# A change to a kernel

A Trainium2 kernel in Tile. Each change is traced through the code before it is run; then its result is given, and at the end why.

## The inputs

From the reference program:

~~~python
D_MODEL = 1024
BATCH = 1
SEQ = 1024
DEPTH = 2
HEAD_DIM = 64
N_A_LAYERS = DEPTH // 2
N_B_LAYERS = DEPTH - N_A_LAYERS
MEM_LEN = 256
MEM_HEADS = 4
MEM_W = MEM_HEADS * HEAD_DIM
CONV_W = D_MODEL - MEM_W
CONV_K = 31
NSA_HEADS = (D_MODEL - MEM_W) // HEAD_DIM
NSA_W = NSA_HEADS * HEAD_DIM
NSA_KV_GROUPS = 2
HEADS_PER_GROUP = NSA_HEADS // NSA_KV_GROUPS
CMP_L = 32
CMP_STRIDE = 16
CMP_HID = 256
SEL_L = 64
N_SEL = 16
WIN = 512
Q_BLOCK = 128
D_FF = 4 * D_MODEL
KV_W = 6 * NSA_KV_GROUPS * HEAD_DIM
A_IN_W = 2 * CONV_W + MEM_W
B_IN_W = NSA_W + MEM_W + 3 * NSA_HEADS
kernel_name = 'yoco_conformer_nsa_hybrid'
_drawn_inputs = setup_inputs
def setup_inputs(seed: int = 0) -> dict:
    key = jax.random.key(seed)
    ks = iter(jax.random.split(key, 32))
    def w(shape, fan_in):
        return jax.random.normal(next(ks), shape, jnp.float32) * fan_in ** -0.5
    def gain(shape):
        return 1.0 + 0.1 * jax.random.normal(next(ks), shape, jnp.float32)
    def bias(shape):
        return 0.01 * jax.random.normal(next(ks), shape, jnp.float32)
    return {
        'x': jax.random.normal(next(ks), (BATCH, SEQ, D_MODEL), jnp.float32),
        'mem': jax.random.normal(next(ks), (BATCH, MEM_LEN, D_MODEL), jnp.float32),
        'norm_mix_g': gain((DEPTH, D_MODEL)),
        'norm_mlp_g': gain((DEPTH, D_MODEL)),
        'mem_norm_g': gain((D_MODEL,)),
        'w_mem_kv': w((DEPTH, D_MODEL, 2 * MEM_W), D_MODEL),
        'mem_q_norm_g': gain((DEPTH, HEAD_DIM)),
        'mem_k_norm_g': gain((DEPTH, HEAD_DIM)),
        'w_out': w((DEPTH, D_MODEL, D_MODEL), D_MODEL),
        'w_mlp_in': w((DEPTH, D_MODEL, D_FF), D_MODEL),
        'w_mlp_out': w((DEPTH, D_FF, D_MODEL), D_FF),
        'a_w_in': w((N_A_LAYERS, D_MODEL, A_IN_W), D_MODEL),
        'a_b_glu': bias((N_A_LAYERS, 2 * CONV_W)),
        'a_dw': w((N_A_LAYERS, CONV_K, CONV_W), CONV_K),
        'a_dw_b': bias((N_A_LAYERS, CONV_W)),
        'a_ln_g': gain((N_A_LAYERS, CONV_W)),
        'a_ln_b': bias((N_A_LAYERS, CONV_W)),
        'b_w_in': w((N_B_LAYERS, D_MODEL, B_IN_W), D_MODEL),
        'b_gate_b': bias((N_B_LAYERS, 3 * NSA_HEADS)),
        'b_q_norm_g': gain((N_B_LAYERS, HEAD_DIM)),
        'kv_norm_g': gain((D_MODEL,)),
        'w_kv': w((D_MODEL, KV_W), D_MODEL),
        'k_norm_g': gain((3, HEAD_DIM)),
        'cmp_pe_k': 0.1 * jax.random.normal(next(ks), (CMP_L, HEAD_DIM), jnp.float32),
        'cmp_pe_v': 0.1 * jax.random.normal(next(ks), (CMP_L, HEAD_DIM), jnp.float32),
        'cmp_w1_k': w((CMP_L * HEAD_DIM, CMP_HID), CMP_L * HEAD_DIM),
        'cmp_w2_k': w((CMP_HID, HEAD_DIM), CMP_HID),
        'cmp_w1_v': w((CMP_L * HEAD_DIM, CMP_HID), CMP_L * HEAD_DIM),
        'cmp_w2_v': w((CMP_HID, HEAD_DIM), CMP_HID),
    }
def setup_inputs(seed=0):
    import zlib
    import numpy as np
    out = dict(_drawn_inputs(seed))
    spreads = {}
    factors = {'mem_norm_g': 6.467,
     'mem_q_norm_g': 8.0,
     'mem_k_norm_g': 8.0,
     'a_b_glu': 8.0,
     'a_dw_b': 5.399,
     'a_ln_b': 8.0,
     'b_gate_b': 28.633,
     'b_q_norm_g': 8.0,
     'kv_norm_g': 3.464,
     'k_norm_g': 8.0,
     'cmp_pe_k': 8.0,
     'cmp_pe_v': 3.608}
    for name, (base, spread) in spreads.items():
        noise = np.random.default_rng([zlib.crc32(name.encode()), seed]).standard_normal(out[name].shape)
        drawn = base * np.exp(spread * noise) if base else spread * noise
        out[name] = __import__('jax').numpy.asarray(drawn.astype(out[name].dtype))
    for name, factor in factors.items():
        out[name] = (out[name] * factor).astype(out[name].dtype)
    return out
~~~

## The kernel

This version passes the check below. Parts that the changes do not touch are left out, as marked.

~~~python
import heapq
from contextlib import ExitStack
import concourse.bass as bass
import concourse.tile as tile
from concourse import mybir
from concourse.masks import make_identity
F32 = mybir.dt.float32
F32R = mybir.dt.float32r
I32 = mybir.dt.int32
AF = mybir.ActivationFunctionType
ALU = mybir.AluOpType
AX = mybir.AxisListType
MIXORD1 = (0, 1, 2, 3, 6, 7, 4, 5)
NHID = 6
# ... lines 15 to 20 stand in the diff
MIXORD0 = (0, 1, 2, 3, 4, 5, 6, 7)
SUBP = (0, 2)
ORDER = "B0A1M0B1A2A3B2A4B3A5B4B5F0M1Z0G0N1"
MQB, HELD = 2, 2
HOP, MEMHOP, AHEAD = 1, 3, 192
MB = (1, 3, 4, 6, 8, 9)
P = 128
KT = 8
HF = 512
NEG = -1e30
C_MIX0, C_MIX1, C_MLP0, C_MLP1, C_KV, C_MEM = 0, 8, 16, 24, 32, 40
C_BGLU, C_LNG, C_LNB, C_PEK, C_PEV, C_DWB = 48, 60, 66, 72, 88, 104
NCOLS = 110
R_MK, R_KN, R_GB = 0, 128, 320
NROWS, NQ = 356, 192
class K:
    def __init__(self):
        self.now = 0.0
        self.queue = []
        self.seq = 0
        self.running = False
    def pe(self, ns):
        self.now += ns
        if not self.running:
            self.run(self.now)
    def run(self, until):
        self.running = True
        while self.queue and self.queue[0][0] <= until:
            t, _, gen = heapq.heappop(self.queue)
            self.now = max(self.now, t)
            wait = next(gen, None)
            if wait is not None:
                self.start(gen, wait)
        self.running = False
    def start(self, gen, wait=0.0):
        self.seq += 1
        heapq.heappush(self.queue, (self.now + wait, self.seq, gen))
    def flush(self):
        self.run(float("inf"))
def mm3(k, ps, terms):
    nc = k.nc
    n = len(terms)
    for i, (lh, ll, rh, rl) in enumerate(terms):
        nc.tensor.matmul(ps, lhsT=lh, rhs=rh, start=(i == 0), stop=False)
        nc.tensor.matmul(ps, lhsT=lh, rhs=rl, start=False, stop=False)
        nc.tensor.matmul(ps, lhsT=ll, rhs=rh, start=False, stop=(i == n - 1))
    return 3 * n * ps.shape[-1] / 2.4
# ... lines 68 to 76 left out
def weight(k, src, scales=None, pool=None, raw=None):
    nc = k.nc
    n = src.shape[-1]
# ... lines 80 to 94 left out
def weights(k, src, n, pool=None):
    out = []
    for a in range(0, src.shape[-1], 512):
        hl = weight(k, src[:, a:min(a + 512, src.shape[-1])], pool=pool)
        out += [hl[:, :, j:j + n] for j in range(0, hl.shape[-1], n)]
    return out
def sq_add(k, acc, xk, first, eng=None):
# ... lines 102 to 104 left out
    else:
        sq = k.tmp.tile([P, HF], F32, tag="sq", name="sq", bufs=2)
        nc.scalar.activation(sq, xk, AF.Square)
        (eng or nc.gpsimd).tensor_tensor(acc, acc, sq, op=ALU.add)
def col_stats(k, parts, n, eps, ps=None):
# ... lines 110 to 112 left out
    for i, a in enumerate(parts):
        for j in range(4):
            nc.tensor.matmul(ps[:, j:j + 1], lhsT=a[:, j * P:(j + 1) * P], rhs=k.ones[:, 0:1],
                             start=(i == 0 and j == 0), stop=(i == len(parts) - 1 and j == 3))
    r = k.tmp.tile([P, 4], F32, tag="nr", name="nr", bufs=2)
# ... lines 118 to 127 left out
def norm_steps(k, act, x, parts, gcol, lo=None):
    nc = k.nc
    d = col_stats(k, parts, 1024, 1e-6)
    yield 5000
    r = col_bcast(k, d)
    for kt in range(KT):
        h = k.tmp.tile([P, HF], F32, tag="sq", name="h", bufs=2)
# ... lines 135 to 140 left out
def head_norm(k, pool, dst, src, nh, grow, eng=None):
    nc = k.nc
    n = src.shape[0]
# ... lines 144 to 146 left out
    nc.vector.tensor_reduce(m, sq.rearrange("p (h d) -> p h d", d=64), axis=AX.X, op=ALU.add)
# ... lines 148 to 150 left out
    d3 = dst.rearrange("p (h d) -> p h d", d=64)
    g3 = grow if len(grow.shape) == 3 else grow[:, None, :].to_broadcast([n, nh, 64])
    nc.vector.tensor_mul(d3, s3, r[:, :, None].to_broadcast([n, nh, 64]))
    (eng or nc.vector).tensor_tensor(d3, d3, g3, op=ALU.mult)
def key_stack(k, pool, kn, nh):
    n = kn.shape[0]
# ... lines 157 to 159 left out
def put_keys(k, khl, dst):
    nc = k.nc
    n, nh = khl.shape[0], khl.shape[1]
# ... lines 163 to 165 left out
    nc.scalar.activation(dst, ps, AF.Copy)
# ... lines 167 to 178 left out
def mem_kv(k, mp, zp, kv0, kv1, kvd, room):
    nc = k.nc
    mh = []
    for i in range(2):
        raw = mp.tile([P, 1024], F32, tag="mraw", name="mraw", bufs=2)
        nc.sync.dma_start(raw, k.i["memT"][i])
        for j in range(2):
            t = k.hid.tile([P, 2, 2, 256], F32R, tag="hid", name="mh", bufs=4)
            for kk in range(2):
# ... lines 188 to 193 left out
                mh.append(t[:, :, kk])
    raws = []
    for i in range(4):
        raws.append(room(i))
        nc.sync.dma_start(raws[i], k.i["w_mem_kv"][0, i])
    yield
    ms, rm, t2 = (zp.tile([P, 2], F32, name=n) for n in ("ms", "rm", "t2"))
# ... lines 201 to 213 left out
    def put(l, tt, ps, KS, V):
        kv = zp.tile([P, HF], F32, tag="kv", name="kv", bufs=2)
        nc.scalar.activation(kv, ps, AF.Copy, scale=rm[:, tt:tt + 1])
        split(nc, V[:, tt, :, 0:64], V[:, tt, :, 64:128], kv[:, 256:].rearrange("p (h d) -> p h d", d=64))
        kn = zp.tile([P, 256], F32, tag="kn", name="kn", bufs=1)
        head_norm(k, zp, kn, kv[:, :256], 4, k.rows[:, R_MK + 64 * l:R_MK + 64 * l + 64])
        khl = key_stack(k, zp, kn, 4)
# ... lines 221 to 236 left out
    nc.sync.dma_start(kvd[:, 0:1024], KS.rearrange("p h t -> p (h t)").bitcast(F32))
    nc.sync.dma_start(kvd[:, 1024:2048], V.rearrange("p t h d -> p (t h d)").bitcast(F32))
    yield
def mem_queries(k, pool, h, mq):
# ... lines 241 to 248 left out
    queries(k, pool, [(slice(2 * b, 2 * b + 2), pss[b]) for b in range(2)], by_pair(mq), k.mqg[:, 0])
def mem_attention(k, mp, q, kv, bufs, dst, tag):
    nc = k.nc
    KS, V = kv
# ... lines 253 to 255 left out
    def values(h, cp, pt):
# ... lines 257 to 259 left out
                nc.tensor.transpose(T[:, kt, c], pt[:, c, kt * P:(kt + 1) * P], k.ident)
        PT = []
        for kt in range(2):
            PT.append(mp.tile([P, 2, 256], F32R, tag="acc", name="PT", bufs=b3))
            split(nc, PT[kt][:, 0], PT[kt][:, 1], T[:, kt].rearrange("p c t -> p (c t)"))
        k.pe(430)
        yield 1300
        O = bank("ps_o")[:, :256]
        for kt in range(2):
            nc.tensor.matmul(O, lhsT=V[:, kt, h], rhs=PT[kt][:, 0], start=(kt == 0), stop=False)
            nc.tensor.matmul(O, lhsT=V[:, kt, h], rhs=PT[kt][:, 1], start=False, stop=(kt == 1))
        ev = mp.tile([64, 2, 256], F32, tag="sq", name="ev", bufs=2)
        nc.scalar.activation(ev[:, 0], O[64:128], AF.Copy)
        nc.vector.tensor_add(ev[:, 1], O[0:64], ev[:, 0])
        nc.sync.dma_start(dst(h, cp), ev[:, 1])
        k.pe(430)
    for cp in range(2):
        for h in range(4):
            Q = query_stack(k, mp, bank("ps_q"), q[:, cp, h], "sq", b1)
            k.pe(214)
            yield 1200
            S = bank("ps_s").rearrange("p (c m) -> p c m", c=2)
            for c in range(2):
                for x in range(2):
                    nc.tensor.matmul(S[:, c], lhsT=Q[:, x, c * P:(c + 1) * P], rhs=KS[:, h], start=(x == 0), stop=(x == 1))
            nm = mp.tile([P, 2], F32, tag="nm2", name="nm", bufs=2)
            ls = mp.tile([P, 2], F32, tag="ls2", name="ls", bufs=2)
            nc.vector.tensor_reduce(nm, S, axis=AX.X, op=ALU.max, negate=True)
            pt = mp.tile([P, 2, 256], F32, tag="a", name="pt", bufs=b2)
            for c in range(2):
                nc.scalar.activation(pt[:, c], S[:, c], AF.Exp, bias=nm[:, c:c + 1], accum_out=ls[:, c:c + 1])
            nc.vector.reciprocal(ls, ls)
            if NRM == 0:
                nc.gpsimd.tensor_tensor(pt, pt, ls[:, :, None].to_broadcast([P, 2, 256]), op=ALU.mult)
            for c in range(2):
                if NRM == 1:
                    nc.scalar.activation(pt[:, c], pt[:, c], AF.Copy, scale=ls[:, c:c + 1])
                if NRM == 2:
                    nc.vector.tensor_scalar(pt[:, c], pt[:, c], ls[:, c:c + 1], None, op0=ALU.mult)
            k.pe(430)
# ... lines 300 to 305 stand in the diff
            raw = act[kt][:, 1].bitcast(F32)
        else:
            raw = pool.tile([P, HF], F32, tag=tag, name="mix", bufs=bufs)
        k.nc.sync.dma_start(raw, src[:, kt])
        split(k.nc, act[kt][:, 0], act[kt][:, 1], raw)
def w_out(k, l, mix, x, resid, order, between=None):
    nc = k.nc
    acc = []
    parts = ((order[:6],), (order[6:],)) if between else ((order[:4], order[4:]),)
    for part in parts:
        if between and part == parts[1]:
            between()
# ... lines 318 to 324 stand in the diff
                    rs.append(x[o + i])
                ps.append(k.psum.tile([P, HF], F32, tag=k.tag, name="ps_wo", bufs=k.nps))
            for kts in part:
                lo = min(kts)
                w = [weights(k, k.i["w_out"][l, o + i][:, P * lo:P * (lo + len(kts))], P) for i in range(WG)]
                for kt in kts:
                    for i in range(WG):
                        wh, wl = (w[i][kt - lo][:, x] for x in range(2))
                        nc.tensor.matmul(ps[i], lhsT=wh, rhs=mix[kt][:, 0], start=kt == part[0][0], stop=False)
                        nc.tensor.matmul(ps[i], lhsT=wh, rhs=mix[kt][:, 1], start=False, stop=False)
                        nc.tensor.matmul(ps[i], lhsT=wl, rhs=mix[kt][:, 0], start=False, stop=kt == part[-1][-1])
            for i in range(WG):
                nc.vector.tensor_add(x[o + i], ps[i], rs[i])
                if part == parts[-1]:
                    if not acc:
                        acc.append(k.tmp.tile([P, HF], F32, tag="acc", name="acc", bufs=2))
                    sq_add(k, acc[0], x[o + i], o + i == 0, nc.vector if o + i > 5 else None)
                    if between:
                        w_scale(k, l, mix[order[o + i]], x[o + i], o + i)
            k.pe(3 * sum(map(len, part)) * WG * HF / 2.4)
    if not between:
        for o in range(KT):
            w_scale(k, l, mix[order[o]], x[o], o)
    return inv_rms(k, acc[0])
def w_scale(k, l, a, x, o):
    nc = k.nc
    g = k.cols[:, (C_MLP0, C_MLP1)[l] + o:][:, 0:1]
    nc.scalar.activation(a[:, 0], x, AF.Copy, scale=g)
    nc.vector.scalar_tensor_tensor(a[:, 1], x, g, a[:, 0].bitcast(F32), op0=ALU.mult, op1=ALU.subtract)
def inv_rms(k, acc):
    ps = k.psum.tile([P, HF], F32, tag=k.tag, name="ps_n", bufs=k.nps)
    d = col_stats(k, [acc], 1024, 1e-6, ps)
    yield None
    r = k.rpool.tile([P, HF], F32, tag="diag", name="r", bufs=1)
    k.nc.scalar.activation(r, col_bcast(k, d, ps), AF.Copy)
    yield r
def mlp(k, l, x, act, rms, after, order, held=0):
    nc = k.nc
    h = [act[kt] for kt in order]
    NC = 16
    marks, r = [], []
    def proj_in(c):
        hs = []
        both = c == 0 and k.nps == 4
        for js in ((0, 1),) if both else ((0,), (1,)):
# ... lines 370 to 383 left out
            for p_ in ps:
                hs.append(k.hid.tile([P, 2, HF], F32R, tag="hid", name="hid", bufs=4))
                a = k.tmp.tile([P, HF], F32, tag="a", name="a", bufs=2)
# ... lines 387 to 390 left out
        marks.append((m, k.last_lo))
# ... lines 392 to 410 left out
class Feed:
    def __init__(self, k, steps, total, weight):
        self.tc, self.steps, self.total, self.weight, self.done, self.at = k.tc, steps, total, weight, 0, 0
    def __call__(self, mark, w):
        self.at += w
        with self.tc.issue_after(mark.ins):
# ... lines 417 to 420 left out
def hidden(k, l, c, j, act, order, r, rms, dst, done):
# ... lines 422 to 437 left out
    a = dst()
# ... lines 439 to 443 left out
class Seven:
    G = 2
    def __init__(self, k, l, x, act, orders, p1, more, slot, hd, cut):
        self.k, self.l, self.x, self.act, self.orders = k, l, x, act, orders
        self.p1, self.more, self.slot, self.hd, self.cut = p1, more, slot, hd, cut
        self.count, self.r, self.marks, self.ring, self.first = 0, ([], []), [], {"b": 0, "w": 0}, True
    def wout(self, c, j, oh):
        return self.k.i["w_mlp_out"][self.l, 2 * c + j][:, oh * 512:oh * 512 + 512]
    def leaf(self):
        self.count += 1
        n = self.count % NHID
        p, b = (self.k.hid, 4) if n < 4 else (self.more, NHID - 4)
        return p.tile([P, 2, HF], F32R, tag="hid", name="leaf", bufs=b)
    def tile(self, c, j, hf, rms, hs):
        k, nc = self.k, self.k.nc
        def done(a):
            if c in self.cut:
                nc.sync.dma_start(self.hd[c, j], a)
            hs.append(self.leaf())
            _, m = split(nc, hs[-1][:, 0], hs[-1][:, 1], a)
            self.marks.append((m, k.last_lo))
        return hidden(k, self.l, c, j, self.act[hf], self.orders[hf], self.r[hf], rms,
                      lambda: k.tmp.tile([P, HF], F32, tag="a", name="a", bufs=2), done)
# ... lines 467 to 475 left out
    def outs(self, cs, hf, hs, after=None):
# ... lines 477 to 496 left out
    def plain(self, groups, hf, rms, after=None):
# ... lines 498 to 508 left out
    def pairs(self, cs, rms):
        k = self.k
        out = []
        for c in cs:
# ... lines 513 to 516 left out
            out.append(t)
        return out
    def late(self, pool, psum, cs, b2, chains, after, sizes, kept=None):
        k, nc, x, slot = self.k, self.k.nc, self.x, self.slot
        add, sub = ALU.add, ALU.subtract
        def tile(tag):
            return pool.tile([P, HF], F32, tag=tag, name=tag, bufs=sizes[tag])
        ops = []
        for c, t in zip(cs, b2):
# ... lines 526 to 545 left out
            ops.append({6: (a11, t2), 7: (a21, b12), 4: (a22, b21), 5: (s1, b11), 3: (a12, b22)})
        for chain in chains:
            ps = [psum.tile([P, HF], F32, tag="mm", name="ps_mo", bufs=6) for _ in range(4)]
            for z, (p, hf, o) in enumerate(chain):
                ws, bs = [], []
                for op in ops:
                    ws.append(slot(self.ring["w"] % 4, [P, 2, HF], F32R, "wl"))
                    self.ring["w"] += 1
                    split(nc, ws[-1][:, 0], ws[-1][:, 1], op[p][0], nc.gpsimd)
                    bs.append(self.leaf())
# ... lines 556 to 559 left out
                        for q, (u, v) in enumerate(((0, 0), (0, 1), (1, 0))):
                            nc.tensor.matmul(ps[i], lhsT=ws[y][:, u, m], rhs=bs[y][:, v], start=z + y + q == 0,
                                             stop=y == self.G - 1 and q == 2, skip_group_check=z > 0)
                    nc.vector.tensor_add(x[hf][o + i], x[hf][o + i], ps[i])
                    if after:
                        after(p, i)
                k.pe(12 * self.G * HF / 2.4)
    def add_p1(self, i):
        for hf, o in ((0, i), (0, i + 4), (1, i), (1, i + 4)):
            self.k.nc.gpsimd.tensor_tensor(self.x[hf][o], self.x[hf][o], self.p1[i], op=ALU.add)
    def lates(self, pool, psum, groups, rms, chains, after, sizes, kept=None):
        cur = self.pairs(groups[0], rms)
        for g, cs in enumerate(groups):
            last = g + 1 == len(groups)
            nxt = None if last else self.pairs(groups[g + 1], rms)
            self.late(pool, psum, cs, cur, chains, after if last else None, sizes, kept)
            if 0 < g < 5:
                self.add_p1(g - 1)
            cur = nxt
CHAINS = (((6, 1, 0), (7, 1, 4), (4, 0, 4)), ((5, 1, 4), (3, 1, 0)))
def conv(k, i, v, taps, out, csum, pool, nd):
    nc = k.nc
    more = None
    acc = k.psum.tile([P, HF], F32, tag="ca", name="ca", bufs=1)
    for lag in range(31):
        src, w = v[:, 32 - lag:32 - lag + HF], taps[:, i, lag:lag + 1]
        if lag == 0:
            nc.vector.tensor_scalar(acc, src, w, k.cols[:, C_DWB + i:C_DWB + i + 1], op0=ALU.mult, op1=ALU.add)
        elif lag < nd:
            nc.vector.scalar_tensor_tensor(out if lag == 30 else acc, src, w, acc, op0=ALU.mult, op1=ALU.add)
        elif lag == nd:
            more = pool.tile([P, HF], F32, tag="cmore", name="cmore", bufs=1)
            nc.scalar.activation(more, src, AF.Copy, scale=w)
        else:
            pr = pool.tile([P, HF], F32, tag="cprod", name="cprod", bufs=2)
            nc.scalar.activation(pr, src, AF.Copy, scale=w)
            nc.gpsimd.tensor_tensor(more, more, pr, op=ALU.add)
    if more is not None:
        nc.vector.tensor_add(out, acc, more)
    if i == 0:
# ... lines 600 to 613 stand in the diff
            for part in range(2):
                ps = k.psum.tile([P, HF], F32, tag="s", name="ps_a", bufs=3)
                k.pe(mm3(k, ps, [(w[part][kt][:, 0], w[part][kt][:, 1], h[hf][kt][:, 0], h[hf][kt][:, 1]) for kt in range(KT)]))
                nc.scalar.activation((a, ps)[part], ps, (AF.Identity, AF.Tanh)[part],
                                     bias=k.bgh[:, 6 * part + i:6 * part + i + 1], scale=0.5)
            nc.vector.scalar_tensor_tensor(v, ps, 1.0, a, op0=ALU.add, op1=ALU.mult)
        def first(i, pr):
            ws[i] = [weights(k, k.i["a_w"][part * 6 + i], P, pr if part and i else None) for part in range(2)]
            vA = ep.tile([P, 32 + HF], F32, tag="vA", name="vA", bufs=3)
            nc.gpsimd.memset(vA[:, 0:32], 0.0)
            half(i, 0, ws[i], vA[:, 32:])
            return vA
        ws = {}
        with tc.tile_pool(name="xfront", bufs=1, side="right") as xp:
            def load(hf):
                x, acc = [], [xp.tile([P, HF], F32, tag="facc", name="facc", bufs=4) for _ in range(2)]
                for kt in range(KT):
                    x.append(xp.tile([P, HF], F32, tag="x", name="x", bufs=15))
                    nc.sync.dma_start(x[kt], k.i["x"][hf, :, kt])
                    if kt < 2:
                        nc.scalar.activation(acc[kt], x[kt], AF.Square)
                        continue
                    sq = xp.tile([P, HF], F32, tag="fsq", name="fsq", bufs=2)
                    nc.scalar.activation(sq, x[kt], AF.Square)
                    j = 1 if kt in (3, 6) else 0
                    (nc.gpsimd if j else nc.vector).tensor_tensor(acc[j], acc[j], sq, op=ALU.add)
                return norm_steps(k, h[hf], x, acc, C_MIX0, lo=nc.gpsimd)
            na = load(0)
            mkv = mem_kv(k, xp, zp, kv, lambda: (mqp.tile([P, 4, 256], F32R, tag="mq0", name="KS1", bufs=2),
                                                 mqp.tile([P, 2, 4, P], F32R, tag="mq0", name="V1", bufs=2)), kvd, room)
            next(mkv)
            next(na)
            nc.sync.dma_start(k.rows, k.i["rows"][:, NQ:].to_broadcast([P, NROWS]))
            qg = k.mqg.rearrange("p l d -> p (l d)")
            nc.sync.dma_start(qg, k.i["rows"][:, :NQ].to_broadcast([P, NQ]))
            nc.vector.tensor_scalar(qg, qg, 0.125, None, op0=ALU.mult)
            next(na, None)
            next(mkv)
            h[1].extend(act_b())
            vA0 = first(0, None)
            nb = load(1)
            next(nb)
            next(nb, None)
            next(mkv)
            k.flush()
        vB, cvs, csum, taps = later()
        pr = left.enter_context(tc.tile_pool(name="pair", bufs=1, side="right"))
        nc.sync.dma_start(taps, k.i["taps"].rearrange("p (i l) -> p i l", i=6))
        def taps_of(i, vA):
            nc.gpsimd.tensor_copy(vB[i][:, 0:32], vA[:, HF:])
            conv(k, i, vA, taps, cvs[i], csum, ep, NDVE)
        k.lo_eng = nc.gpsimd
        taps_of(0, vA0)
        for what, i in zip(ORDER[::2], map(int, ORDER[1::2])):
            if what == "F":
                last = finish(cvs, csum)
                with tc.high_priority():
                    next(last)
            elif what == "G":
                with tc.high_priority():
                    marks = next(last)
            elif what == "N":
                with ExitStack() as after:
                    for m in marks:
                        after.enter_context(tc.issue_after(m.ins))
                    next(mqs, None)
                nc.sync.dma_start(m0d[:, 0:1024], mq.rearrange("p a h f -> p (a h f)"))
            elif what == "M":
                mq = mqp.tile([P, 2, 4, P], F32, tag="mq", name="mq0", bufs=1 + (MQB == 2))
                mqs = mem_queries(k, pr, h[i], mq)
                next(mqs)
# ... lines 685 to 695 stand in the diff
                half(i, 1, ws[i], vB[i][:, 32:])
        k.flush()
def mem_dst(mixd, hf):
    return lambda h, cp: mixd[hf, (h % 2) * 64:(h % 2) * 64 + 64, 6 + h // 2, cp * 256:cp * 256 + 256]
def conv_norm(k, mix, cvs, csum, early, order):
    nc = k.nc
    ps = k.psum.tile([P, HF], F32, tag=k.tag, name="ps_mu", bufs=k.nps)
    for n, t in enumerate((csum, cvs[5])):
        nc.tensor.matmul(ps, lhsT=k.ones, rhs=t, start=n == 0, stop=n == 1)
    acc = k.psum.tile([P, HF], F32, tag="ca", name="csq", bufs=1)
    for n, i in enumerate(order):
        c = cvs[i]
        nc.vector.scalar_tensor_tensor(c, ps, -1.0 / 768, c, op0=ALU.mult, op1=ALU.add)
        if n == 0:
            mark = nc.scalar.activation(acc, c, AF.Square)
            continue
        t = k.tmp.tile([P, HF], F32, tag="a", name="csq", bufs=2)
        mark = nc.scalar.activation(t, c, AF.Square)
        nc.vector.tensor_add(csum if n == 5 else acc, acc, t)
    d = col_stats(k, [csum], 768, 1e-5)
    r = col_bcast(k, d)
    k.marks = [mark] if early else []
    yield
    for n, i in enumerate(order):
        c, g, b = cvs[i], k.lngh[:, i:i + 1], k.lnbh[:, i:i + 1]
        nc.vector.scalar_tensor_tensor(c, r, g, c, op0=ALU.mult, op1=ALU.mult)
        z = k.tmp.tile([P, HF], F32, tag="sq", name="z", bufs=2)
        if ZP:
            nc.gpsimd.tensor_scalar(z, c, b, None, op0=ALU.add)
        else:
            nc.scalar.activation(z, c, AF.Identity, bias=b)
        t = k.tmp.tile([P, HF], F32, tag="a", name="t", bufs=2)
        nc.scalar.activation(t, c, AF.Tanh, bias=b)
        nc.vector.scalar_tensor_tensor(t, t, 1.0, z, op0=ALU.add, op1=ALU.mult)
        a, b = split(nc, mix[i][:, 0], mix[i][:, 1], t, nc.gpsimd if n in LOP else None)
        k.marks += [a, b] if n > 3 else []
def proj(k, h, srcs, scol, n=256):
    nc = k.nc
    per = 512 // n
    pss = [k.psum.tile([P, HF], F32, tag="a", name="ps_tok", bufs=4) for _ in range(4 // per)]
    kt = 0
    for src in srcs:
        parts = src.shape[-1] // n
        hl = weight(k, src, [k.cols[:, scol + kt + j:scol + kt + j + 1] for j in range(parts)])
        for c in range(4):
# ... lines 741 to 743 left out
            for j in range(parts):
# ... lines 745 to 749 left out
        kt += parts
# ... lines 751 to 757 left out
def queries(k, pool, pss, dst, g):
    nc = k.nc
    m = pool.tile([P, 16], F32, tag="hm", name="hm", bufs=2)
    for cs, ps in pss:
        n, c = cs.stop - cs.start, cs.start % 2
        nc.scalar.activation(dst[cs.start // 2][:, c:c + n], ps.rearrange("p (c h d) -> p c h d", c=n, d=64), AF.Copy)
        nc.scalar.activation(ps, ps, AF.Square)
        nc.vector.tensor_reduce(m[:, 4 * cs.start:4 * cs.stop], ps.rearrange("p (h d) -> p h d", d=64), axis=AX.X,
                                op=ALU.add)
    r = head_scale(k, pool, m, 16, pss[0][1])
    for b, d4 in enumerate(dst):
# ... lines 769 to 771 left out
def by_pair(mq):
    return [mq[:, a].rearrange("p h (c d) -> p c h d", c=2) for a in range(2)]
# ... lines 774 to 886 left out
def kv_tok(k, h, hf, cp, b, Kd, Vd):
# ... lines 888 to 892 left out
    for i in range(2):
# ... lines 894 to 897 left out
        nc.vector.tensor_reduce(m[:, 4 * i:4 * i + 4].rearrange("p (c g) -> p c g", c=2), p5[:, :, 1], axis=AX.X, op=ALU.add)
# ... lines 899 to 933 left out
def nsa(k, pool, psum, hf, q, mq, gate, KcS, Vc, masks, Kd, Vd, kvd, pslot, mem_dst, out, feed):
# ... lines 935 to 947 left out
    def mem_query(cp, h, *_):
        return query_stack(k, pool, bank(), mq[:, cp, h], "Q", 2)
# ... lines 950 to 952 left out
    def mem_scores(Q, cp, h, KS, V):
# ... lines 954 to 959 left out
        nc.vector.tensor_reduce(nm, S, axis=AX.X, op=ALU.max, negate=True)
# ... lines 961 to 965 left out
        return [(pt[:, :, kt * P:(kt + 1) * P], V[:, kt, h]) for kt in range(2)], False, mem_dst(h, cp)
    def scores(Q, c, g, j, KS, V):
# ... lines 968 to 978 left out
        if hf == 0:
# ... lines 980 to 982 left out
            parts = [(Sp[:, :, :Ws], r[:, 1]), (Wp[:, :, :Ww], r[:, 2])]
# ... lines 984 to 989 left out
        else:
# ... lines 991 to 997 left out
            parts = [(Sa, f[:, 0]), (Sb[:, :, :Ws - HF], r[:, 1]), (Wp, f[:, 1]), (sm[:, :, 0:P], r[:, 2])]
# ... lines 999 to 1004 left out
        for i in range(2):
            for chunk in chunks:
                ps = bank()
                at, mms, where = 0, [], []
                for keys, pieces in chunk:
                    b = at
                    for piece in pieces:
                        where.append((b, piece))
                        b += piece[0]
                    out_ = ps[:, at:b]
                    if len(keys.shape) == 3:
# ... lines 1016 to 1020 left out
                for a, (w, dst, mask, ix) in where:
                    if dst is None:
                        continue
                    m, s = nm[:, ix, i:i + 1], ps[:, a:a + w]
                    if mask is None:
                        nc.vector.tensor_reduce(m, s, axis=AX.X, op=ALU.max, negate=True)
# ... lines 1027 to 1030 left out
                    nc.scalar.activation(dst[:, i, 0:w], s, AF.Exp, bias=m, scale=1.0 if mask is None else -1.0, accum_out=l)
# ... lines 1032 to 1037 left out
        elif c == 0:
# ... lines 1039 to 1046 left out
        for t, sc in parts:
            nc.gpsimd.tensor_tensor(t, t, sc[:, :, None].to_broadcast([P, 2, t.shape[-1]]), op=ALU.mult)
# ... lines 1049 to 1052 left out
    def values(blocks, twice, dst):
        O = psum.tile([P, HF], F32, tag="o", name="ps_o", bufs=1)[:, :256]
        first = True
        for x in range(0, len(blocks), 2):
# ... lines 1057 to 1065 left out
            PT = pool.tile([P, 2, 512], F32R, tag="PT", name="PT", bufs=NPT)
# ... lines 1067 to 1084 left out
        nc.sync.dma_start(dst, ev.rearrange("p (i t) -> p i t", i=2) if twice else ev)
    def units():
        KS = pool.tile([P, 4, 256], F32R, tag="KS", name="KSm", bufs=1)
        V = pool.tile([P, 2, 4, P], F32R, tag="V", name="Vm", bufs=1)
        nc.sync.dma_start(KS.bitcast(F32), kvd[:, 0:1024].rearrange("p (h t) -> p h t", h=4))
        nc.sync.dma_start(V.bitcast(F32), kvd[:, 1024:2048].rearrange("p (t h d) -> p t h d", t=2, h=4))
# ... lines 1091 to 1115 left out
def attention(k, hf, x, acc, act, slot, pslot, gate, KcS, Vc, hTA, tail, masks, mixd, kvd, Kd, Vd, between):
    nc, tc, ins = k.nc, k.tc, k.i
    h = act
    with tc.tile_pool(name=f"psa{hf}", bufs=1, space=bass.MemoryType.PSUM) as k.psum, \
            tc.tile_pool(name=f"lay2{hf}", bufs=1, side="right") as lay, \
            tc.tile_pool(name=f"wa{hf}", bufs=1, side="right") as k.wpool:
        lay.tile([P, 40], F32, name="lay2")
        with tc.tile_pool(name=f"na{hf}", bufs=1, side="right") as k.tmp:
            k.start(norm_steps(k, h, x, [acc], None))
            k.flush()
        with tc.tile_pool(name=f"pa{hf}", bufs=1, side="right") as cp:
            steps = cmp_kv(k, cp, h, hf, slot, KcS, Vc, hTA, tail)
            next(steps)
            mq = slot(3, [P, 2, 4, P], F32, "mq")
            pss = proj(k, h, [ins["b_wm"][:, kt * 292:kt * 292 + 292] for kt in range(KT)], C_MIX1, 292)
# ... lines 1131 to 1135 left out
            queries(k, cp, [(cs, ps[:, :256]) for cs, ps in pss], by_pair(mq), k.mqg[:, 1])
# ... lines 1137 to 1143 left out
            for j in range(3):
                queries(k, cp, proj(k, h, [ins["b_wq"][j, i] for i in range(4)], C_MIX1),
                        [q[j][:, 2 * a:2 * a + 2].rearrange("p c (h d) -> p c h d", d=64) for a in range(2)], k.mqg[:, 2])
    feed = between()
    with tc.tile_pool(name=f"lay4{hf}", bufs=1, side="right") as lay, \
            tc.tile_pool(name=f"nsa{hf}", bufs=1, side="right") as pool, \
            tc.tile_pool(name=f"psn{hf}", bufs=1, space=bass.MemoryType.PSUM) as psum:
        lay.tile([P, 40], F32, name="lay4")
        nsa(k, pool, psum, hf, q, mq, gate, KcS[hf], Vc[hf], masks, Kd, Vd, kvd, pslot, mem_dst(mixd, hf), mixd[hf], feed)
def build(tc, ins, out):
    nc = tc.nc
    k = K()
    k.nc, k.tc, k.i = nc, tc, ins
    k.nraw, k.nhl, k.tag, k.lo_eng = NRAW, NHL, "mm", nc.gpsimd
    def pool(es, name, side="left"):
        return es.enter_context(tc.tile_pool(name=name, bufs=1, side=side))
    def lay(es, size, name, side="left"):
        if size:
            pool(es, name, side).tile([P, size // 4], F32, name=name)
    def psum_pool(name):
        return tc.tile_pool(name=name, bufs=1, space=bass.MemoryType.PSUM)
    with ExitStack() as es:
        cp = pool(es, "const")
        dram = es.enter_context(tc.tile_pool(name="scr", bufs=1, space=bass.MemoryType.DRAM))
        k.cols = cp.tile([P, NCOLS], F32, name="cols")
        k.rows = cp.tile([P, NROWS], F32, name="rows")
        nc.sync.dma_start(k.cols, ins["cols"])
# ... lines 1171 to 1179 left out
        xs = dram.tile([2, P, KT, HF], F32, name="xs")
        mixd = dram.tile([2, P, KT, HF], F32, name="mixd")
        kvd = dram.tile([P, 2048], F32, name="kvd")
        Kd = dram.tile([P, 2, 2, 1024], F32, name="Kd")
        Vd = dram.tile([P, 2, 2, 8, P], F32, name="Vd")
        k.wpool = pool(es, "w")
        k.hid = pool(es, "hid")
        k.tmp = pool(es, "tmp")
        k.rpool = k.tmp
        lay(es, 832, "lay0")
        ap = pool(es, "act")
        def act_tiles(hf):
            return [ap.tile([P, 2, HF], F32R, tag=f"act{hf}{kt}", name=f"act{hf}{kt}", bufs=1) for kt in range(KT)]
        def slots(p, name):
            return lambda j, shape, dtype, nm: p.tile(shape, dtype, tag=f"{name}{j}", name=nm, bufs=1)
        pslot = [slots(ap, f"act{hf}") for hf in range(2)]
        act = [act_tiles(0), []]
        rest, cv = ExitStack(), ExitStack()
        def conv_out(hf):
            cp = pool(cv, f"cv{hf}", "right")
            return [cp.tile([P, HF], F32, name=f"conv{hf}{i}") for i in range(6)], cp.tile([P, HF], F32, name=f"csum{hf}")
        def later():
            rp = pool(rest, "vB", "right")
            kept.append([rp.tile([P, 32 + HF], F32, name=f"vB{i}") for i in range(6)])
            kept.extend(conv_out(0))
            kept.append(rp.tile([P, 6, 31], F32, name="taps"))
            return kept
        kept = []
        k.nps = 4
        psA = ExitStack()
        k.psum = psA.enter_context(psum_pool("ps0"))
        kl = K()
        kl.__dict__.update({n: v for n, v in k.__dict__.items() if n not in ("now", "queue", "seq", "running")})
        kl.tag, kl.nps = "s", 3
        def finish_conv(hf, cvs, csum):
            steps = conv_norm(kl, act[hf], cvs, csum, hf == 0, [i for i in (MIXORD0, MIXORD)[hf] if i < 6])
            next(steps)
            yield
            if hf == 1:
# ... lines 1219 to 1226 stand in the diff
        gate = late.tile([P, 8, 36], F32, name="gate")
        KcS = [late.tile([P, 2, 64], F32R, name=f"KcS{v}") for v in range(2)]
        Vc = [late.tile([P, 2, P], F32R, name=f"Vc{v}") for v in range(2)]
        hTA = late.tile([P, 2, 64], F32, name="hTA")
        tail = late.tile([P, 4, 8], F32, name="tail")
        masks = (late.tile([P, 5 * P], F32, name="edge"), late.tile([P, 8, 64], F32, name="cm"))
        lay(es, 768, "lay1")
        xp = pool(es, "x")
        xslot = [slots(xp, f"x{hf}") for hf in range(2)]
        def x_tiles(hf):
            ts = [xslot[hf](j, [P, 2, HF], F32, f"x{hf}{j}") for j in range(4)]
            return [ts[kt // 2][:, kt % 2] for kt in range(KT)]
        x = [x_tiles(0)]
        def acc_tile(kk):
            return kk.tmp.tile([P, HF], F32, tag="acc", name="acc", bufs=2)
        k.lo_eng = nc.gpsimd
        def after0(hf, acc):
            def after(o):
                if o == 0:
                    acc.append(acc_tile(k))
                nc.sync.dma_start(xs[hf, :, o], x[hf][o])
                sq_add(k, acc[0], x[hf][o], o == 0)
            return after
        ka = K()
        ka.nc, ka.tc, ka.i = nc, tc, ins
        ka.cols, ka.rows, ka.ident, ka.ones = k.cols, k.rows, k.ident, k.ones
        ka.mqg, ka.kng = k.mqg, k.kng
# ... lines 1254 to 1272 stand in the diff
        marks = next(rest0)
        k.flush()
        x.append(x_tiles(1))
        nsa_masks(k, *masks)
        nc.gpsimd.tensor_scalar(KcS[0][:, :, 32:64], k.ident[:, 0:64].rearrange("p (a b) -> p a b", a=2), 0.0, None,
                                op0=ALU.mult)
        for i in range(6):
            with tc.issue_after(marks[MB[i]][0].ins), tc.issue_after(marks[MB[i]][1].ins):
                conv(k, i, vB[i], taps, cvs[i], csum, None, NDVEB)
        with tc.high_priority():
            with tc.tile_pool(name="ln1", bufs=1, side="right") as kl.tmp:
                list(finish_conv(1, cvs, csum))
            cv.close()
            rest.close()
            with tc.tile_pool(name="wo", bufs=1, side="right") as kl.wpool:
                kl.tmp, kl.rpool, kl.lo_eng, kl.nraw, kl.nhl = k.tmp, k.tmp, k.lo_eng, NRAW, NHL
                r = iter(list(w_out(kl, 0, act[1], x[1], ins["x"][1], MIXORD)))
        list(rest0)
        psA.close()
        k.psum = es.enter_context(psum_pool("ps2"))
        k.nps = 2
        def attend(hf, acc, between):
            attention(ka, hf, x[hf], acc, act[hf], xslot[hf], pslot[hf], gate, KcS, Vc, hTA, tail, masks, mixd, kvd, Kd,
                      Vd, between)
        attend(0, acc[0], lambda: None)
        acc = []
        list(mlp(k, 0, x[1], act[1], r, after0(1, acc), MIXORD))
        k.flush()
        hd = dram.tile([16, 2, P, HF], F32, name="hd")
        groups = [(c, c + 1) for c in range(0, 16, 2)]
        m1 = Seven(k, 1, x, act, (MIXORD, MIXORD1), None, pool(es, "hid2"), pslot[0], hd, range(16))
        feed = []
        def between():
            act[0], x[0] = act_tiles(0), x_tiles(0)
            load_mix(k, act[0], mixd[0], MIXORD, k.wpool, "raw", k.nraw)
            rms0 = w_out(k, 1, act[0], x[0], xs[0], MIXORD)
            m1.p1 = [k.tmp.tile([P, HF], F32, tag="acc" if i < 2 else "sq", name="p1", bufs=2) for i in range(4)]
            todo = m1.plain(groups, 0, rms0)
            feed.append(Feed(k, todo, 16 * 72 - 48, 8 * MEMHOP + 156 * HOP))
# ... lines 1312 to 1314 left out
        attend(1, acc[0], between)
# ... lines 1316 to 1318 left out
        ps3 = es.enter_context(psum_pool("ps3"))
        with tc.tile_pool(name="wb", bufs=1, side="right") as wb:
            ka.psum, ka.wpool, ka.tmp, ka.tag, ka.nps = ps3, k.wpool, wb, "mm", 6
            ka.nraw, ka.nhl = NRAW, NHL
            load_mix(ka, act[1], mixd[1], MIXORD1)
            rms1 = iter(list(w_out(ka, 1, act[1], x[1], xs[1], MIXORD1)))
# ... lines 1325 to 1329 left out
        k.flush()
def pack(inputs):
# ... lines 1332 to 1334 left out
    def kin(w):
        n = w.shape[1] // 128
        return c(w.reshape(8, 128, n, 128).transpose(2, 1, 0, 3).reshape(n, 128, 1024))
    def ktok(w, per):
        n = w.shape[1]
# ... lines 1340 to 1355 left out
    return {
# ... lines 1357 to 1361 left out
        "w_out": np.stack([kin(g["w_out"][l]) for l in range(L)]),
# ... lines 1363 to 1371 left out
def kernel(**inputs):
# ... lines 1373 to 1376 left out
    arrays, ins = {}, {}
    for name, a in pack(inputs).items():
        arrays[f"in_{name}_dram"] = a
        ins[name] = nc.dram_tensor(f"in_{name}_dram", a.shape, mybir.dt.from_np(a.dtype), kind="ExternalInput").ap()
    out = nc.dram_tensor("out_0_dram", (2, P, KT, HF), F32, kind="ExternalOutput").ap()
    with tile.TileContext(nc, schedule_with_timeline_sim=True) as tc:
        build(tc, ins, out)
# ... lines 1384 to 1386 left out
~~~

## The check

Each version is built for the chip and then run in the instruction-level simulator with its race detector on. The run must end, and the outputs must be finite and agree with the reference within bounds. A version can fail by a data race, a semaphore race, a deadlock, NaN or inf, wrong values, a read of memory that it has not written, or a refusal by the build. The simulator fills memory that was never written with NaN and refuses most reads of bytes that still belong to an earlier tile. Tile gives a tile its slot at its first write; tiles of one tag take their slots in the order in which the code first writes them, while other ready work may be reordered; a deadlock over slots is found when the kernel is built. The race detector takes semaphore waits and drains, with what follows from them, as order. Queue order serves between TensorE's matmuls and transposes, except in the row-tile case below; on another engine it does not order a compute instruction's write after an earlier compute instruction's read, whatever the distance. It also counts as data races, when nothing orders them, two engines on one PSUM bank and 32-partition quadrant, reads included; two matmuls from different row tiles of one tiling mode into one bank and quadrant; and two Pool instructions in which different Q7 cores both read or both write the same 16 partitions, the cores being counted from each operand's start partition. A wait on an engine's compute instruction covers its earlier compute instructions. Most reads of SBUF or PSUM bytes last written under another tensor's name are refused, padding included.

## Change 1, to the kernel above

~~~diff
--- before.py
+++ after.py
@@ -15,6 +15,7 @@
 NRAW, NHL, NRAWA, NHLA, NPT = 3, 5, 3, 4, 3
 NDVE, NDVEB, MAPOS = 22, 31, 1
 NRM = 1
+LAYX = 0
 ZP, LOP = 0, (1, 3, 5)
 WG = 2
 MIXORD = (4, 5, 6, 7, 0, 1, 2, 3)
@@ -300,6 +301,18 @@
             k.start(values(h, cp, pt), 4000)
             yield 1700
     yield 6000
+class Halves:
+    def __init__(self, k):
+        self.k, self.n = k, {}
+    def tile(self, shape, dtype, tag, name, bufs):
+        if tag in ("nm2", "ls2"):
+            return self.k.tmp.tile(shape, dtype, tag=tag, name=name, bufs=bufs)
+        if name not in self.n:
+            self.n[name] = [self.k.hid.tile([P, 2, HF], F32R, tag="hid", name=name, bufs=4), 0]
+        t, i = self.n[name]
+        self.n[name][1] += 1
+        t = t[:shape[0], i % 2].rearrange("p (a f) -> p a f", a=2)
+        return t if dtype == F32R else t.bitcast(F32)
 def load_mix(k, act, src, kts, pool=None, tag="raw", bufs=2):
     for kt in kts:
         if pool is None:
@@ -318,7 +331,10 @@
         for o in range(0, KT, WG):
             rs, ps = [], []
             for i in range(WG):
-                if part == parts[0]:
+                if between and part == parts[0]:
+                    rs.append(x[o + i])
+                    nc.sync.dma_start(rs[i], resid[:, o + i])
+                elif part == parts[0]:
                     rs.append(k.tmp.tile([P, HF], F32, tag="a", name="rs", bufs=2))
                     nc.sync.dma_start(rs[i], resid[:, o + i])
                 else:
@@ -600,14 +616,16 @@
         nc.gpsimd.tensor_copy(csum, out)
     elif i < 5:
         nc.gpsimd.tensor_tensor(csum, csum, out, op=ALU.add)
-def layer0(k, act, later, finish, kvd, m0d, room, act_b):
+def layer0(k, act, later, finish, dst, kvd, m0d, room, act_b):
     nc, tc = k.nc, k.tc
     h = act
     with ExitStack() as left:
+        ep = left.enter_context(tc.tile_pool(name="early", bufs=1, side="left"))
+        zp = left.enter_context(tc.tile_pool(name="mkvz", bufs=1, side="left"))
+        if LAYX:
+            left.enter_context(tc.tile_pool(name="layx", bufs=1, side="left")).tile([P, LAYX // 4], F32, name="layx")
         lp = left.enter_context(tc.tile_pool(name="mkv0", bufs=1, side="left"))
         kv = (lp.tile([P, 4, 256], F32R, name="KS0"), lp.tile([P, 2, 4, P], F32R, name="V0"))
-        ep = left.enter_context(tc.tile_pool(name="early", bufs=1, side="left"))
-        zp = left.enter_context(tc.tile_pool(name="mkvz", bufs=1, side="left"))
         mqp = left.enter_context(tc.tile_pool(name="mq0", bufs=1, side="left"))
         def half(i, hf, w, v):
             a = ep.tile([P, HF], F32, tag="glu", name="glu", bufs=1)
@@ -685,11 +703,15 @@
                 if i == 1:
                     continue
                 next(mqs, None)
-                nc.sync.dma_start(m0d[:, 3072:4096], mq.rearrange("p a h f -> p (a h f)"))
+                mq0 = mq
                 nc.sync.dma_start(m0d[:, 1024:2048], kv[0].rearrange("p h t -> p (h t)").bitcast(F32))
                 nc.sync.dma_start(m0d[:, 2048:3072], kv[1].rearrange("p t h d -> p (t h d)").bitcast(F32))
             elif what == "Z":
                 next(mkv)
+            elif what == "X":
+                k.start(mem_attention(k, Halves(k), mq0, kv, (2, 2, 2, 1), dst, "s"))
+            elif what == "Y":
+                k.flush()
             elif what == "A":
                 taps_of(i, first(i, pr))
             else:
@@ -1219,8 +1241,8 @@
                 load_mix(k, act[hf], mixd[hf], (6, 7), kl.tmp, "a", 2)
             next(steps, None)
             yield kl.marks
-        m0d = dram.tile([P, 4096], F32, name="m0d")
-        layer0(k, act, later, lambda *a: finish_conv(0, *a), kvd, m0d,
+        m0d = dram.tile([P, 3072], F32, name="m0d")
+        layer0(k, act, later, lambda *a: finish_conv(0, *a), mem_dst(mixd, 0), kvd, m0d,
                lambda i: pslot[1](4 + i, [P, 2 * HF], F32, "mkvw"), lambda: act_tiles(1))
         vB, cvs, csum, taps = kept
         late = pool(es, "late")
@@ -1254,19 +1276,14 @@
         ka.lo_eng = nc.vector
         ka.nraw, ka.nhl, ka.tag, ka.nps, ka.nc_, ka.nt_ = NRAWA, NHLA, "a", 4, 3, 2
         cv.close()
+        r = w_out(k, 0, act[0], x[0], ins["x"][0], MIXORD0,
+                  lambda: load_mix(k, act[0], mixd[0], (6, 7), k.tmp, "a", 2))
         cvs, csum = conv_out(1)
-        mqA = xslot[1](3, [P, 2, 4, P], F32, "mqA")
         mq = xslot[1](0, [P, 2, 4, P], F32, "mqB")
         kv = (xslot[1](1, [P, 4, 256], F32R, "KS0B"), xslot[1](2, [P, 2, 4, P], F32R, "V0B"))
         nc.sync.dma_start(mq, m0d[:, 0:1024].rearrange("p (a h f) -> p a h f", a=2, h=4))
         nc.sync.dma_start(kv[0].bitcast(F32), m0d[:, 1024:2048].rearrange("p (h t) -> p h t", h=4))
         nc.sync.dma_start(kv[1].bitcast(F32), m0d[:, 2048:3072].rearrange("p (t h d) -> p t h d", t=2, h=4))
-        nc.sync.dma_start(mqA, m0d[:, 3072:4096].rearrange("p (a h f) -> p a h f", a=2, h=4))
-        k.start(mem_attention(k, k.tmp, mqA, kv, (2, 2, 2, 1), mem_dst(mixd, 0), "s"), 0)
-        def mem_tiles():
-            k.flush()
-            load_mix(k, act[0], mixd[0], (6, 7), k.tmp, "a", 2)
-        r = w_out(k, 0, act[0], x[0], ins["x"][0], MIXORD0, mem_tiles)
         k.start(mem_attention(k, k.tmp, mq, kv, (2, 2, 2, 1), mem_dst(mixd, 1), "s"), 20000)
         acc = []
         rest0 = mlp(k, 0, x[0], act[0], r, after0(0, acc), MIXORD0, HELD)
~~~

### Trace

1. The diff in order.
 - Hunk 1 adds `LAYX = 0`.
 - Hunk 2 adds class `Halves`, which serves `nm2`/`ls2` from `k.tmp` and other names from halves of `[P, 2, HF]` tiles of tag `hid` (bufs 4).
 - Hunk 3 lets `w_out`, when `between` is set, DMA the residual into `x[o + i]` instead of an `rs` tile of tag `a`.
 - Hunk 4 adds `dst` to `layer0`, opens `early` and `mkvz` before `mkv0`, and adds a guarded `layx` pool.
 - Hunk 5 replaces the store of `mq` to `m0d[:, 3072:4096]` with `mq0 = mq` and adds branches for `"X"` and `"Y"`.
 - Hunk 6 shrinks `m0d` to `[P, 3072]` and passes `mem_dst(mixd, 0)`.
 - Hunk 7 moves `w_out` for half 0 ahead of `conv_out(1)`, with a lambda for `between`. It deletes `mqA`, its load, the `k.start` of half 0's `mem_attention`, and `mem_tiles` with its `k.flush()`.

2. Hunk 1 and the pool reorder. With `LAYX = 0` the `if LAYX:` body never runs, so `LAYX // 4` never makes an empty tile. The pools `early`, `mkvz`, `mkv0` and `mq0` all enter the same `left` stack, so they still close in reverse order. Their tile sizes do not change, so the left-side sum is unaltered. `ep` and `zp` are bound before `half`, `first` and the `mem_kv(k, xp, zp, ...)` call use them. This closes.

3. Hunk 3: is the residual safe in `x[o + i]`? First trip, o = 0: `rs` = [x[0], x[1]], each filled by `nc.sync.dma_start(rs[i], resid[:, o + i])`. Then `nc.vector.tensor_add(x[o + i], ps[i], rs[i])` reads and writes the same bytes element by element, with PSUM as its only other input, so there is one PSUM operand as VectorE demands. A middle trip, o = 4, does the same with x[4], x[5]; the last, o = 6, with x[6], x[7].
 In the second part the condition `between and part == parts[0]` is false, `elif part == parts[0]` is false, and the `else` takes `rs.append(x[o + i])`, the partial sum of part one. That is the intended sum. Tile places the DMA-to-VectorE wait. For calls without `between`, the `elif` keeps the old path. This closes.

4. Hunk 5, the store at M0. The loop walks `zip(ORDER[::2], map(int, ORDER[1::2]))`. With M0, `i == 1` is false, `next(mqs, None)` finishes the queries, `mq0 = mq` binds a name, and the two stores put `kv` in columns 1024:3072 of `m0d`. At N1, columns 0:1024 receive the second `mq`. So 0:3072 is all written, and the later loads read 0:1024, 1024:2048 and 2048:3072. The deleted load of 3072:4096 was the only printed reader beyond 3072. The shrink closes.

5. The new branches: which letters does `ORDER` hold? Its line is untouched by hunk 1, whose context ends at `MIXORD`:
 `ORDER = "B0A1M0B1A2A3B2A4B3A5B4B5F0M1Z0G0N1"`.
 Split by pairs: B0, A1, M0, B1, A2, A3, B2, A4, B3, A5, B4, B5, F0, M1, Z0, G0, N1. The set of letters is A, B, F, G, M, N, Z. There is no X and no Y. Therefore `k.start(mem_attention(k, Halves(k), mq0, kv, (2, 2, 2, 1), dst, "s"))` is never reached, and neither is the new `k.flush()`. `Halves` is never constructed and `dst` is never called.

6. Who else starts half 0's memory attention in layer 0? Hunk 7 removes `k.start(mem_attention(k, k.tmp, mqA, kv, (2, 2, 2, 1), mem_dst(mixd, 0), "s"), 0)`. What remains is the call with `mem_dst(mixd, 1)`, which writes `mixd[1, ...]` only, since `mem_dst` indexes `mixd[hf, ...]`. The other printed user of `mem_dst(mixd, 0)` is `attention` through `attend(0, ...)`, which stands much later in `build` and belongs to layer 1. `finish_conv` reads `mixd[hf]` with `load_mix` for hf = 1 and does not write it. Thus nothing writes `mixd[0, :, 6:8]` before layer 1.

7. When is that region read? `w_out` has no `yield` in its body; it ends in `return inv_rms(k, acc[0])`. So the call runs at once. MIXORD0 is (0, 1, 2, 3, 4, 5, 6, 7), so `parts` is ((0..5),) then ((6, 7),). Part one uses `mix[0]` to `mix[5]`, which come from `conv_norm`. Before part two, `between()` runs `load_mix(k, act[0], mixd[0], (6, 7), k.tmp, "a", 2)`, whose body does
 `k.nc.sync.dma_start(raw, src[:, kt])` for kt = 6 and 7, that is `mixd[0][:, 6]` and `mixd[0][:, 7]`, each [128, 512] of float32.
 Could a later write get ahead of it? The next write of those bytes is traced after the read, so it follows as a write after read. In the code as printed, this read even precedes the first traced write to any part of `mixd`, because the start for half 1 comes after `w_out`.

8. What follows. `mixd` is a DRAM scratch tile made by `dram.tile([2, P, KT, HF], F32, name="mixd")`, and no printed line fills it. The two loads fetch bytes that no instruction wrote, which the simulator holds as NaN. `split` turns `raw` into the high and low parts of `act[0][6]` and `act[0][7]`, and the part-two matmuls (`start=kt == part[0][0]`, so at kt = 6) spread this over every column of PSUM. Then `tensor_add` puts it into all eight `x[0]` tiles. So NaN values would also follow downstream, but the read of unwritten memory comes first. Every schedule has it, since the writer does not exist.

9. The moved `w_out` otherwise. `cv.close()` still precedes it, `conv_out(1)` now allocates after it on the right side, and `w_out` takes its tiles from `k.tmp`, `k.wpool` and PSUM. `mq` and `kv` for half 1 are loaded afterwards into `xslot[1]`, and `x.append(x_tiles(1))` still comes after the `k.flush()`. Removing `mem_tiles` drops one flush; the queue then holds only whatever earlier code left, and layer0 itself ends in `k.flush()`. Nothing here fails sooner.

10. `Halves`, if it were reached: the V-stationary path asks tag `"sq"` for `ev` with shape `[64, 2, 256]`, cut by `t[:shape[0], i % 2]`, and `PT` arrives as F32R. This is moot for the check, because step 5 shows the class is dead code here.

11. Weighing. One fault is certain on every schedule: layer 0 reads `mixd[0]`, tiles 6 and 7, with its only layer-0 producer deleted and the replacement parked behind letters that `ORDER` does not contain. NaN in outputs ranks second as its consequence. The code looks like a half of a change whose schedule string was not updated, and not like a stub for timing. The forecast is a failure as a read of memory never written.

Verdict before the run: it reads memory that it has not written, or goes out of bounds (chance of passing: 2 in 100).

### Result

The version produced NaN or inf.

~~~text
NonfiniteError: mixd_74 has 65536 nan elements, 100%
~~~

## Trying a fix

Steps 5 to 8 already found this. `mixd_74` is the scratch tile `mixd`, and 65536 is 128 × 512, one `src[:, kt]` load, wholly NaN because `ORDER` never names `X`. The schedule must start and flush that attention after `Z0` and `N1`.

~~~diff
--- before.py
+++ after.py
@@ -22,5 +22,5 @@
 MIXORD0 = (0, 1, 2, 3, 4, 5, 6, 7)
 SUBP = (0, 2)
-ORDER = "B0A1M0B1A2A3B2A4B3A5B4B5F0M1Z0G0N1"
+ORDER = "B0A1M0B1A2A3B2A4B3A5B4B5F0M1Z0G0N1X0Y0"
 MQB, HELD = 2, 2
 HOP, MEMHOP, AHEAD = 1, 3, 192
~~~

`X0` starts the attention and `Y0` drains it, so all of `mixd[0]`, tiles 6 and 7, is written before `load_mix`. At the end, the `mh` tiles and the second query's banks have had their last use. `Halves` likely needs four `hid` tiles (`Q`, `pt`, `PT`, `ev`), which equals `bufs=4`. A fifth name in the left-out `query_stack`, or a slot cycle in the moved `w_out`, is the remaining risk. Chance of passing: 80 in 100.

The patched version passed the check.

The pass confirms that the missing dispatch letter was the fault, and shows that no deadlock over slots arose; the patched version was not run on a chip. The patch cures the fault and adds no ordering rule. With `X0` started only after `N1` and flushed at once, the attention's code stands after all of half 0's convolution work; the convolutions of half 1 come later, in `build`. `Y0` adds nothing at this place, because `layer0` calls `k.flush()` right after the loop; `X0` alone is the cure. The placement and the four `hid` names rest on guesses at left-out lines. The "must" of the try is not shown for `N1`.

## Why change 1 failed

The deciding rule is the code's own: a branch of the dispatch loop runs only if its letter stands in `ORDER`, and a DRAM scratch tile holds no result of the kernel until some instruction writes it. Before the change, the direct `k.start` for half 0, followed by `k.flush()` in `mem_tiles`, wrote the tiles before the load. By the code, a chip would be harmed too: it would carry whatever bytes DRAM held into layer 0's result; this was not run.

The trace in hindsight. The cause was found, and steps 5 to 8 decided it: no X in `ORDER`, the old start removed, and `load_mix` reading `mixd[0]` at kt 6 and 7.

Step 11 and the verdict missed only the class: they forecast "a read of memory never written" and put "NaN in outputs" second. The unwritten bytes are indeed read, but the check reported them as NaN. Step 8's "the read of unwritten memory comes first" holds as the order of events, since the message names `mixd` itself and no tensor downstream of it.

Step 10 named no fault that the failing version could reach; the patched version does reach `Halves` and passed. Steps 2 to 4 and 9 are consistent with that pass, though it settles nothing about a chip.

To carry over. When a change moves a producer into a branch picked by a schedule string, check that the string holds that letter, and that every removed start has a replacement that runs before the first load of its DRAM tile.
